# A change to a kernel

A Trainium2 kernel in raw Bass. Each change is traced through the code before it is run; then its result is given, and at the end why.

## The inputs

From the reference program:

~~~python
D_MODEL = 1024
BATCH = 1
SEQ = 256
DEPTH = 2
N_HEADS = 16
N_KV_HEADS = 4
HEAD_DIM = D_MODEL // N_HEADS
KV_GROUP = N_HEADS // N_KV_HEADS
QKV_DIM = (N_HEADS + 2 * N_KV_HEADS) * HEAD_DIM
SCALE = HEAD_DIM ** -0.5
GRID_W = 64
ROPE_THETA = 10000.0
ROPE_AXIS_DIM = HEAD_DIM // 2
Q_BLOCK = 128
WINDOW = 128
N_MIXERS = 2
N_REL_BUCKETS = 32
REL_MAX_DIST = 128
N_GROUPS = 4
EXPERTS_PER_GROUP = 4
N_EXPERTS = N_GROUPS * EXPERTS_PER_GROUP
TOP_K_IN_GROUP = 2
D_EXPERT = D_MODEL // 2
NORM_EPS = 1e-6
NEG_INF = -1e30
kernel_name = 'hybrid_axial_window_gqa_hier_moe_encoder'
_drawn_inputs = setup_inputs
def setup_inputs(seed: int = 0) -> dict:
    key = jax.random.key(seed)
    ks = jax.random.split(key, 16)
    f32 = jnp.float32
    nrm = lambda k, shape, scale: jax.random.normal(k, shape, f32) * scale
    return {
        'x': nrm(ks[0], (BATCH, SEQ, D_MODEL), 1.0),
        'ln_mix': 1.0 + nrm(ks[1], (DEPTH, D_MODEL), 0.02),
        'w_qkv': nrm(ks[2], (DEPTH, D_MODEL, QKV_DIM), D_MODEL ** -0.5),
        'q_norm': 1.0 + nrm(ks[3], (DEPTH, HEAD_DIM), 0.02),
        'k_norm': 1.0 + nrm(ks[4], (DEPTH, HEAD_DIM), 0.02),
        'w_o': nrm(ks[5], (DEPTH, N_HEADS * HEAD_DIM, D_MODEL), (N_HEADS * HEAD_DIM) ** -0.5),
        'rel_bias': nrm(ks[6], (N_HEADS, N_REL_BUCKETS), 0.5),
        'sinks': nrm(ks[7], (DEPTH // N_MIXERS, N_HEADS), 0.5),
        'ln_ffn': 1.0 + nrm(ks[8], (DEPTH, D_MODEL), 0.02),
        'w_group': nrm(ks[9], (DEPTH, D_MODEL, N_GROUPS), D_MODEL ** -0.5),
        'w_expert': nrm(ks[10], (DEPTH, D_MODEL, N_EXPERTS), D_MODEL ** -0.5),
        'w1': nrm(ks[11], (DEPTH, N_EXPERTS, D_MODEL, D_EXPERT), D_MODEL ** -0.5),
        'w3': nrm(ks[12], (DEPTH, N_EXPERTS, D_MODEL, D_EXPERT), D_MODEL ** -0.5),
        'w2': nrm(ks[13], (DEPTH, N_EXPERTS, D_EXPERT, D_MODEL), D_EXPERT ** -0.5),
    }
def setup_inputs(seed=0):
    import zlib
    import numpy as np
    out = dict(_drawn_inputs(seed))
    spreads = {}
    factors = {'ln_mix': 8.0, 'q_norm': 3.485, 'k_norm': 8.0, 'sinks': 8.0}
    for name, (base, spread) in spreads.items():
        noise = np.random.default_rng([zlib.crc32(name.encode()), seed]).standard_normal(out[name].shape)
        drawn = base * np.exp(spread * noise) if base else spread * noise
        out[name] = __import__('jax').numpy.asarray(drawn.astype(out[name].dtype))
    for name, factor in factors.items():
        out[name] = (out[name] * factor).astype(out[name].dtype)
    return out
~~~

## The kernel

This version passes the check below. Parts that the changes do not touch are left out, as marked.

~~~python
from contextlib import ExitStack
import concourse.bass as bass
import numpy as np
from concourse import mybir
F32 = mybir.dt.float32
I32 = mybir.dt.int32
ALU = mybir.AluOpType
ACT = mybir.ActivationFunctionType
AX = mybir.AxisListType.X
P = 128
D = 1024
SEQ = 256
TT = SEQ // P
KB = D // P
DEPTH = 2
HEADS, KV_HEADS, HD = 16, 4, 64
NQ, NKV = HEADS * HD, KV_HEADS * HD
QKV = NQ + 2 * NKV
SCALE = HD ** -0.5
EPS = 1e-6
NEG = -1e30
WINDOW = 128
BUCKETS = 32
GROUPS, PER_GROUP = 4, 4
EXPERTS = GROUPS * PER_GROUP
DE = 512
FB = DE // P
PAIRS = EXPERTS // 2
SLOTS = 64
ROUNDS = SEQ // SLOTS
UNIT = 4096
# ... lines 32 to 38 stand in the diff
    before = (i[:, None] < i[None, :]).astype(np.float32)
    slot = np.broadcast_to(np.arange(SLOTS, dtype=np.float32), (P, SLOTS))
    group = np.broadcast_to(np.arange(EXPERTS, dtype=np.float32) // PER_GROUP, (P, EXPERTS))
    half = HD // 4
    freqs = np.float32(10000.0) ** (-(np.arange(half, dtype=np.float32) * np.float32(2.0) / np.float32(HD // 2)))
    pos = np.arange(SEQ)
# ... lines 45 to 48 left out
    rel = np.arange(REL) - (SEQ - 1)
    n = np.abs(rel)
    nb = BUCKETS // 2
# ... lines 52 to 55 left out
    spread = np.zeros((BUCKETS + 1, REL), np.float32)
    spread[bucket, np.arange(REL)] = 1.0 / SCALE
    spread[BUCKETS, n > WINDOW] = 1.0 / SCALE
    return table, spread
def encoder(nc, x, ln_mix, w_qkv, q_norm, k_norm, w_o, rel_bias, sinks, ln_ffn, w_group, w_expert,
            w1, w3, w2, table, spread, out):
    with ExitStack() as ctx:
        def sb(name, shape, dt=F32):
            return ctx.enter_context(nc.sbuf_tensor(name, shape, dt))
        def sem(name):
            return ctx.enter_context(nc.semaphore(name))
        x_sb = sb("x_sb", [P, TT, D])
        ring = sb("ring", [P, 6, UNIT])
        attw = sb("attw", [P, 5, UNIT])
        work = sb("work", [P, UNIT])
# ... lines 71 to 73 left out
        ropet = sb("ropet", [P, 2, 2, TT, HD])
        wr = sb("wr", [P, KB, LOGITS])
        gqk = sb("gqk", [P, DEPTH, 2, HD])
        gains = sb("gains", [P, 2 * DEPTH, KB])
        sink = sb("sink", [P, HEADS])
        stat = sb("stat", [P, 70])
        posm = sb("posm", [P, TT, EXPERTS])
        comb = sb("comb", [P, TT, EXPERTS])
        flag = sb("flag", [P, DEPTH], I32)
        ps = ctx.enter_context(nc.psum_tensor("ps", [P, 8, 512], F32))
        bias_dram = nc.dram_tensor("bias_rows", (HEADS, REL), F32, kind="Internal").ap()
# ... lines 85 to 87 left out
        before, o = consts[:, o:o + P], o + P
# ... lines 89 to 91 left out
        def ring_w13(which, e):
            return ring[:, 2 * which + e, :].rearrange("p (k f) -> p k f", k=KB)
        def ring_w2(e):
            return ring[:, 4 + e, :].rearrange("p (k f) -> p k f", k=FB)
        wqkv = [attw[:, u, :].rearrange("p (k f) -> p k f", k=KB) for u in range(3)]
        wo = attw[:, 3:5, :].rearrange("p u f -> p (u f)").rearrange("p (b f) -> p b f", b=KB)
        pair1_w13 = [[attw[:, 2 * which + e, :].rearrange("p (k f) -> p k f", k=KB) for e in range(2)] for which in range(2)]
        pair1_w2 = [attw[:, 4, :].rearrange("p (k f) -> p k f", k=FB), ring_w2(1)]
        kn = attw[:, 0, 0:512].rearrange("p (t c) -> p t c", t=TT)
        vv = attw[:, 0, 512:1024].rearrange("p (t c) -> p t c", t=TT)
        kT = attw[:, 0, 1024:1536].rearrange("p (a t) -> p a t", a=2)
        qn = attw[:, 0, 1536:2560].rearrange("p (b c) -> p b c", b=2)
        qT = attw[:, 1, 0:2048].rearrange("p (a t j q) -> p a t j q", a=2, t=TT, j=4)
        prob = attw[:, 1, 2048:4096].rearrange("p (b h k) -> p b h k", b=4, h=2)
        pT = attw[:, 2, :].rearrange("p (b c t q) -> p b c t q", b=2, c=2, t=TT)
        xT = work[:, 0:2048].rearrange("p (k t) -> p k t", k=KB)
# ... lines 108 to 119 stand in the diff
        hT = work[:, 2560:3072].rearrange("p (k s) -> p k s", k=FB)
        pcT = work[:, 3072:3328].rearrange("p (t c) -> p t c", t=TT)
        pg = work[:, 3328:3584].rearrange("p (t e s) -> p t e s", t=TT, e=2)
        pc = work[:, 3584:3840].rearrange("p (t e s) -> p t e s", t=TT, e=2)
        rt = [work[:, 2048 + 64 * n:2112 + 64 * n] for n in range(14)]
        top_at = work[:, 3840:3840 + 8 * 2 * TT].bitcast(mybir.dt.uint32)
        ssq, ms, root, rstd = stat[:, 0:2], stat[:, 2:4], stat[:, 4:6], stat[:, 6:8]
        ms_r2 = stat[:, 8:10]
        hs, hm, hr, hrq = (stat[:, 10 + 8 * n:18 + 8 * n] for n in range(4))
        mx, nb, sm, sd, se, rc, rs = (stat[:, 42 + 4 * n:46 + 4 * n].rearrange("p (b h) -> p b h", b=2) for n in range(7))
# ... lines 130 to 136 stand in the diff
        bias_landed = [sem(f"bias_landed{b}") for b in range(4)]
        consts_set, gains_turned, gains_ready = sem("consts_set"), sem("gains_turned"), sem("gains_ready")
        bias_made, bias_copied, rope_ready = sem("bias_made"), sem("bias_copied"), sem("rope_ready")
        squared, ms_ready, root_ready, rstd_ready = sem("squared"), sem("ms_ready"), sem("root_ready"), sem("rstd_ready")
        xt_done, xt_copied = sem("xt_done"), sem("xt_copied")
        qkv_done, sq_done, hms_ready, hroot_ready = sem("qkv_done"), sem("sq_done"), sem("hms_ready"), sem("hroot_ready")
        qkn_ready, turned, turn_copied = sem("qkn_ready"), sem("turned"), sem("turn_copied")
        scored, max_ready, exp_done, p_ready = sem("scored"), sem("max_ready"), sem("exp_done"), sem("p_ready")
        pt_done, pt_copied, pv_done, o_copied = sem("pt_done"), sem("pt_copied"), sem("pv_done"), sem("o_copied")
        wo_done, attn_added = sem("wo_done"), sem("attn_added")
        logits_done, exp_in, exp_out, sel_ready = sem("logits_done"), sem("exp_in"), sem("exp_out"), sem("sel_ready")
        pos_done, routed, flag_ready = sem("pos_done"), sem("routed"), sem("flag_ready")
        moe_out_dve, moe_out_act = sem("moe_out_dve"), sem("moe_out_act")
        dve_step, act_step = sem("dve_step"), sem("act_step")
        class MoeSems:
            def __init__(self, tag, credit):
                self.pg_built = sem(tag + "pg_built")
                self.pc_built = sem(tag + "pc_built")
                self.gathered = sem(tag + "gathered")
                self.xg_copied = sem(tag + "xg_copied")
                self.pc_turned = sem(tag + "pc_turned")
                self.pct_copied = sem(tag + "pct_copied")
                self.w1_used = sem(tag + "w1_used")
                self.w3_used = sem(tag + "w3_used")
                self.silu_done = sem(tag + "silu_done")
                self.h_ready = sem(tag + "h_ready")
                self.ht_done = sem(tag + "ht_done")
                self.ht_copied = sem(tag + "ht_copied")
                self.w2_used = sem(tag + "w2_used")
                self.y0_copied = sem(tag + "y0_copied")
                self.y1_copied = sem(tag + "y1_copied")
                self.scattered = sem(tag + "scattered")
                self.credit = credit
        main = MoeSems("m_", 0)
        extra = [MoeSems(f"x{L}_", 1) for L in range(DEPTH)]
        extra_landed = [sem(f"extra_landed{L}") for L in range(DEPTH)]
        pair1_landed = [sem(f"pair1_landed{u}") for u in range(5)]
# ... lines 174 to 176 left out
        w2v = w2.rearrange("l e (k p) f -> l e p k f", p=P)
        def more_rounds(eng, L):
            eng.wait_ge(flag_ready, L + 1)
            return eng.value_load(flag[0:1, L:L + 1], min_val=0, max_val=1) > 0
        block = ctx.enter_context(nc.Block())
        @block.sync
# ... lines 183 to 189 stand in the diff
                    sp.dma_start(wo[HD * c:HD * c + HD, 4 * a:4 * a + 4, :], wov[c, :, a]).then_inc(wo_landed, 16)
            def load_unit(L, pair, u, landed, dst=None):
                view = (w1v, w3v, w2v)[u // 2]
                if dst is None:
                    dst = ring_w2(u % 2) if u >= 4 else ring_w13(u // 2, u % 2)
                sp.dma_start(dst, view[L, 2 * pair + u % 2]).then_inc(landed, 16)
            def load_when_free(L, pair, done):
                for u in range(6):
                    if u == 0:
                        sp.wait_ge(main.w1_used, done)
                    if u == 2:
                        sp.wait_ge(main.w3_used, done)
                    if u == 4:
# ... lines 203 to 210 stand in the diff
            sp.dma_start(bias_dram, bias_rows).then_inc(bias_written, 16)
            load_wqkv(0, 2)
            for a in range(2):
                load_wo(0, a)
            for u in range(6):
# ... lines 216 to 222 stand in the diff
                load_unit(L, 1, 3, pair1_landed[3], pair1_w13[1][1])
                load_unit(L, 1, 4, pair1_landed[4], pair1_w2[0])
                sp.wait_ge(main.w1_used, n + 1)
                load_unit(L, 2, 0, ring_landed[0])
                load_unit(L, 2, 1, ring_landed[1])
                sp.wait_ge(main.w3_used, n + 1)
                load_unit(L, 2, 2, ring_landed[2])
                load_unit(L, 2, 3, ring_landed[3])
                sp.wait_ge(main.w2_used, 2 * (n + 1))
                load_unit(L, 1, 5, ring_landed[5])
                load_unit(L, 2, 4, ring_landed[4])
                if L + 1 < DEPTH:
                    sp.wait_ge(main.w1_used, n + 2)
                    load_wqkv(L + 1, 0)
                    load_wqkv(L + 1, 1)
                    sp.wait_ge(main.w3_used, n + 2)
                    load_wqkv(L + 1, 2)
                    load_wo(L + 1, 0)
                sp.wait_ge(main.w2_used, 2 * (n + 2))
                load_unit(L, 2, 5, ring_landed[5])
                if L + 1 < DEPTH:
                    load_wo(L + 1, 1)
                with sp.Fori(3, PAIRS) as i:
                    load_when_free(L, i, n + i)
                with sp.If(more_rounds(sp, L)):
                    with sp.Fori(0, ROUNDS - 1) as r:
                        with sp.Fori(0, PAIRS) as i:
                            sp.wait_ge(extra[L].w2_used, r * (2 * PAIRS) + 2 * i + 1)
                            for u in range(6):
                                load_unit(L, i, u, extra_landed[L])
                    sp.wait_ge(extra[L].scattered, (ROUNDS - 1) * PAIRS)
                if L + 1 < DEPTH:
                    load_when_free(L + 1, 0, n + PAIRS)
            for tt in range(TT):
                if tt == 0:
                    sp.wait_ge(moe_out_dve, 2 * DEPTH)
                else:
                    sp.wait_ge(moe_out_act, 2 * DEPTH)
                sp.dma_start(out.rearrange("b (t p) d -> p (b t) d", p=P)[:, tt, :],
                             x_sb[:, tt, :]).then_inc(out_written, 16)
            sp.wait_ge(out_written, 16 * TT)
        @block.gpsimd
        def _(pool):
            def load_router(L):
                pool.dma_start(wr[:, :, 0:GROUPS], w_group[L].rearrange("(k p) g -> p k g", p=P)).then_inc(wr_landed, 16)
                pool.dma_start(wr[:, :, GROUPS:LOGITS], w_expert[L].rearrange("(k p) g -> p k g", p=P)).then_inc(wr_landed, 16)
            for L in range(DEPTH):
                for w, g in enumerate((q_norm, k_norm)):
                    pool.dma_start(gqk[:, L, w, :], g[L:L + 1, :].broadcast_to([P, HD])).then_inc(small_landed, 16)
            pool.dma_start(sink[:, :], sinks.broadcast_to([P, HEADS])).then_inc(small_landed, 16)
            load_router(0)
# ... lines 274 to 280 stand in the diff
                c, jj = b % 2, b // 2
                h = 8 * a + 4 * c + 2 * jj
                if u >= 4:
# ... lines 284 to 297 stand in the diff
                    if n == 0:
                        act.wait_ge(x_landed[tt], 16)
                    elif n % 2:
                        act.wait_ge(attn_added, 4 * (n // 2) + 2 * tt + 2)
                    else:
                        act.wait_ge(moe_out_dve, n)
# ... lines 304 to 306 left out
                    act.activation(square_dump, x_sb[:, tt, :], ACT.Square,
# ... lines 308 to 310 left out
            for L in range(DEPTH):
                square_x(2 * L)
                if L == 0:
                    act.wait_ge(bias_made, 1)
                    act.copy(bias_rows, ps[0:HEADS, 3, 0:REL]).then_inc(bias_copied, 1)
                for g in range(6):
                    nh = KV_HEADS if g < 2 else 8
                    act.wait_ge(qkv_done, 6 * L + g + 1)
# ... lines 319 to 324 left out
                    act.activation(sq[:, 0:nh * HD], ps[:, g, 0:nh * HD], ACT.Square).then_inc(sq_done, 1)
                    act.wait_ge(hms_ready, 6 * L + g + 1)
                    act.activation(hr[:, 0:nh], hm[:, 0:nh], ACT.Sqrt).then_inc(hroot_ready, 1)
                    if g == 3:
                        act.wait_ge(turned, 5 * L + 1)
                        act.copy(kT.rearrange("p a t -> p (a t)"), ps[:, 6, :]).then_inc(turn_copied, 1)
                    if g == 4:
                        act.wait_ge(turned, 5 * L + 2)
                        act.copy(qT[:, 0, 0].rearrange("p j q -> p (j q)"), ps[:, 7, :]).then_inc(turn_copied, 1)
                for n, (a, tt) in enumerate(((0, 1), (1, 0), (1, 1))):
                    act.wait_ge(turned, 5 * L + 3 + n)
                    act.copy(qT[:, a, tt].rearrange("p j q -> p (j q)"), ps[:, 6 + n % 2, :]).then_inc(turn_copied, 1)
                def copy_probs(u):
                    s, b = divmod(u, 4)
# ... lines 339 to 345 stand in the diff
                    act.wait_ge(max_ready, DUOS * L + u + 1)
                    if u >= 4:
                        act.wait_ge(pt_done, DUOS * L + u - 3)
                    for h in range(2):
                        src, scale = (ps[:, u % 4, 256 * h:256 * h + 256], SCALE) if L == 0 else (prob[:, u % 4, h, :], 1.0)
                        last = act.activation(prob[:, u % 4, h, :], src, ACT.Exp, bias=nb[:, u % 2, h:h + 1],
                                              scale=scale, accum_out=sm[:, u % 2, h:h + 1])
# ... lines 353 to 360 stand in the diff
                    act.wait_ge(exp_in, 2 * L + n + 1)
                    if n == 0:
                        act.activation(rt[8][:, 0:TT * GROUPS], rt[8][:, 0:TT * GROUPS], ACT.Exp).then_inc(exp_out, 1)
                    else:
                        act.activation(rt[9][:, 0:TT], rt[9][:, 0:TT], ACT.Exp).then_inc(exp_out, 1)
                def moe_pair(m, R, i):
# ... lines 367 to 383 left out
                for half in range(2):
                    act.copy(x_sb[:, 1, 512 * half:512 * half + 512], ps[:, 2 + half, :]).then_inc(moe_out_act, 1)
        @block.vector
        def _(dve):
            steps = [0]
            def step(ins):
                steps[0] += 1
                ins.then_inc(dve_step, 1)
                dve.wait_ge(dve_step, steps[0])
            dve.memset(ones[:, :], 1.0)
            dve.memset(rel_t[BUCKETS:BUCKETS + 1, :], NEG).then_inc(consts_set, 1)
            dve.wait_ge(gains_turned, 1)
            dve.tensor_copy(gains.rearrange("p n k -> p (n k)"), ps[:, 0, 0:2 * DEPTH * KB]).then_inc(gains_ready, 1)
            dve.tensor_copy(rel_t[0:BUCKETS, :], ps[0:BUCKETS, 0, 64:64 + HEADS]).then_inc(gains_ready, 1)
            def make_rotary_tables():
                dve.wait_ge(small_landed, SMALL)
                dve.wait_ge(table_landed, 16)
                for w in range(2):
                    g = gqk[:, 0, w, :].rearrange("p (a f s) -> p a f s", a=2, f=2)
                    for tt in range(TT):
                        for f in range(2):
                            dve.tensor_tensor(ropet[:, w, 0, tt, :].rearrange("p (a f s) -> p a f s", a=2, f=2)[:, :, f, :],
                                              g[:, :, f, :], rope_raw[:, 0, tt], ALU.mult)
                            ins = dve.scalar_tensor_tensor(
                                ropet[:, w, 1, tt, :].rearrange("p (a f s) -> p a f s", a=2, f=2)[:, :, f, :],
                                g[:, :, 1 - f, :], -1.0 if f == 0 else 1.0, rope_raw[:, 1, tt], ALU.mult, ALU.mult)
                ins.then_inc(rope_ready, 1)
# ... lines 411 to 418 left out
            def copy_xt(n, only=None):
                for tt in range(TT) if only is None else [only]:
                    for kh in range(2):
                        dve.wait_ge(xt_done, 4 * n + 2 * tt + kh + 1)
                        g = gains[:, n // 2 + DEPTH * (n % 2), 4 * kh:4 * kh + 4].unsqueeze(2).broadcast_to([P, 4, P])
                        dve.tensor_tensor(xT[:, 4 * kh:4 * kh + 4, P * tt:P * tt + P],
                                          ps[:, 4 + 2 * tt + kh, :].rearrange("p (k q) -> p k q", k=4), g,
                                          ALU.mult).then_inc(xt_copied, 1)
            def head_norm(L, g):
                tt, part = g % 2, g // 2
                nh = KV_HEADS if part == 0 else 8
                w = nh * HD
# ... lines 431 to 437 left out
                step(dve.tensor_tensor(heads(t0), heads(ps[:, g, :]), hs[:, 0:nh].unsqueeze(2).broadcast_to([P, nh, HD]), ALU.mult))
                if part == 0:
                    dve.wait_ge(qkv_done, 6 * L + 2)
                    dve.tensor_scalar(vv[:, tt, :], ps[:, g, 256:512], rstd[:, tt:tt + 1], None, ALU.mult)
                    dst = kn[:, tt, :].rearrange("p (h d) -> p h d", h=nh)
                    shaped = lambda ap: ap[:, 0:w].rearrange("p (h d) -> p h d", h=nh)
                else:
                    slot = 2 * (part - 1) + tt
                    if slot >= 2:
                        dve.wait_ge(turned, 5 * L + slot)
                    dst = qn[:, slot % 2, :].rearrange("p (j c d) -> p c j d", j=4, c=2)
                    shaped = lambda ap: ap[:, 0:w].rearrange("p (c j d) -> p c j d", j=4, c=2)
                which = 0 if part else 1
                if L == 0:
                    C, S = ropet[:, which, 0, tt, :], ropet[:, which, 1, tt, :]
                    step(dve.tensor_tensor(heads(t1), heads(t0), C.unsqueeze(1).broadcast_to([P, nh, HD]), ALU.mult))
                    split = lambda ap: ap[:, 0:w].rearrange("p (h a f s) -> p h a f s", h=nh, a=2, f=2)
                    Sf = S.rearrange("p (a f s) -> p a f s", a=2, f=2)
                    for f in range(2):
                        for a in range(2):
                            ins = dve.tensor_tensor(split(t2)[:, :, a, f, :], split(t0)[:, :, a, 1 - f, :],
                                                    Sf[:, a, f, :].unsqueeze(1).broadcast_to([P, nh, HD // 4]), ALU.mult)
                    step(ins)
                    dve.tensor_tensor(dst, shaped(t1), shaped(t2), ALU.add).then_inc(qkn_ready, 1)
                else:
                    gain = gqk[:, L, which, :]
                    if part:
                        for c in range(2):
                            ins = dve.tensor_tensor(dst[:, c], shaped(t0)[:, c], gain.unsqueeze(1).broadcast_to([P, 4, HD]), ALU.mult)
                    else:
                        ins = dve.tensor_tensor(dst, shaped(t0), gain.unsqueeze(1).broadcast_to([P, nh, HD]), ALU.mult)
                    ins.then_inc(qkn_ready, 1)
            def duo_max(L, u):
                bank = ps[:, u % 4, :].rearrange("p (h k) -> p h k", h=2)
                dve.wait_ge(scored, DUOS * L + u + 1)
                if L == 0:
                    step(dve.tensor_reduce(mx[:, u % 2, :], bank, AX, ALU.max))
                    dve.tensor_scalar(nb[:, u % 2, :], mx[:, u % 2, :], -SCALE, None, ALU.mult).then_inc(max_ready, 1)
                    return
                s, b = divmod(u, 4)
                h0 = 8 * (s % 2) + 4 * (b % 2) + 2 * (b // 2)
                dve.wait_ge(bias_landed[b], 16 * (s + 1))
# ... lines 480 to 486 stand in the diff
                dve.tensor_scalar(nb[:, u % 2, :], mx[:, u % 2, :], -1.0, None, ALU.mult).then_inc(max_ready, 1)
            def duo_scale(L, u):
                dve.wait_ge(exp_done, DUOS * L + u + 1)
                total = sm[:, u % 2, :]
                if L == 1:
                    step(dve.tensor_tensor(rs[:, u % 2, :], total, se[:, u % 2, :], ALU.add))
                    total = rs[:, u % 2, :]
                step(dve.reciprocal(rc[:, u % 2, :], total))
                for h in range(2):
                    ins = dve.tensor_scalar(prob[:, u % 4, h, :], prob[:, u % 4, h, :], rc[:, u % 2, h:h + 1], None, ALU.mult)
                ins.then_inc(p_ready, 1)
# ... lines 498 to 504 stand in the diff
            by_tile = lambda n, w: rt[n][:, 0:TT * w].rearrange("p (t w) -> p t w", t=TT)
            lg8, top_g, le, off, lm, top_e = (by_tile(0, 8), by_tile(1, 8), by_tile(2, E), by_tile(3, E), by_tile(4, E),
                                              by_tile(5, 8))
            oh1, sel, eg, e12 = by_tile(6, E), by_tile(7, E), by_tile(8, GROUPS), rt[9][:, 0:TT]
            oh2, sum_g, first_w, second_w, raw = by_tile(10, E), rt[11][:, 0:TT], rt[12][:, 0:TT], rt[12][:, 8:8 + TT], by_tile(13, E)
            at_g = top_at[:, 0:8 * TT].rearrange("p (t w) -> p t w", t=TT)
            at_e = top_at[:, 8 * TT:16 * TT].rearrange("p (t w) -> p t w", t=TT)
            def choose(L):
# ... lines 513 to 517 left out
                for vals, top, at in ((lg8, top_g, at_g), (lm, top_e, at_e)):
                    for tt in range(TT):
                        ins = dve.max(top[:, tt, :], vals[:, tt, :])
                    step(ins)
                    for tt in range(TT):
                        ins = dve.max_index(at[:, tt, :], top[:, tt, :], vals[:, tt, :])
                    step(ins)
                    if vals is lg8:
                        for tt in range(TT):
                            ins = dve.tensor_scalar(off[:, tt, :], group_no, at[:, tt, 0:1], NEG, ALU.not_equal, ALU.mult)
                        step(ins)
                        step(dve.tensor_tensor(lm, le, off, ALU.add))
                for tt in range(TT):
                    ins = dve.tensor_scalar(oh1[:, tt, :], slot_no[:, 0:E], at_e[:, tt, 0:1], None, ALU.is_equal)
                step(ins)
                for tt in range(TT):
                    ins = dve.scalar_tensor_tensor(sel[:, tt, :], slot_no[:, 0:E], at_e[:, tt, 1:2], oh1[:, tt, :],
                                                   ALU.is_equal, ALU.add)
                ins.then_inc(sel_ready, 1)
# ... lines 537 to 544 left out
            def place(L):
                dve.wait_ge(pos_done, L + 1)
                step(dve.scalar_tensor_tensor(posm[:, :, 0:E], ps[:, 7, 0:TT * E].rearrange("p (t w) -> p t w", t=TT),
                                              1.0, sel, ALU.add, ALU.mult))
                step(dve.tensor_scalar(posm[:, :, 0:E], posm[:, :, 0:E], -1.0, None, ALU.add))
# ... lines 550 to 565 left out
            def build_gather(m, pair):
                for tt in range(TT):
                    for e in range(2):
                        ins = dve.tensor_scalar(pg[:, tt, e, :], slot_no, column(posm, tt, 2 * pair + e), rstd[:, tt:tt + 1],
                                                ALU.is_equal, ALU.mult)
                ins.then_inc(m.pg_built, 1)
            def build_combine(m, pair):
                for tt in range(TT):
                    for e in range(2):
                        ins = dve.tensor_scalar(pc[:, tt, e, :], slot_no, column(posm, tt, 2 * pair + e),
                                                column(comb, tt, 2 * pair + e), ALU.is_equal, ALU.mult)
                ins.then_inc(m.pc_built, 1)
            def copy_gathered(L, m, n, half):
                dve.wait_ge(m.gathered, 2 * n + half + 1)
                g = gains[:, L + DEPTH, 4 * half:4 * half + 4].unsqueeze(2).broadcast_to([P, 4, P])
                dve.tensor_tensor(xg[:, 4 * half:4 * half + 4, :], ps[:, 7 - half, :].rearrange("p (k s) -> p k s", k=4), g,
                                  ALU.mult).then_inc(m.xg_copied, 1)
            def moe_pair(L, m, R, i, last=False):
                n = PAIRS * R + i
                if not last:
# ... lines 586 to 591 left out
                if not last:
# ... lines 593 to 595 left out
                if not last:
                    copy_gathered(L, m, n + 1, 1)
            def moe_round(L, m, R):
                for half in range(2):
                    copy_gathered(L, m, PAIRS * R, half)
                with dve.Fori(0, PAIRS - 1) as i:
                    moe_pair(L, m, R, i)
# ... lines 603 to 610 stand in the diff
                if L == 0:
                    make_rotary_tables()
                for g in range(6):
                    head_norm(L, g)
                for u in range(DUOS):
# ... lines 616 to 624 stand in the diff
                    dve.wait_ge(wo_done, 4 * L + n + 1)
                    xs = x_sb[:, tt, 512 * half:512 * half + 512]
                    dve.tensor_tensor(xs, xs, ps[:, n, :], ALU.add).then_inc(attn_added, 1)
                    if n == 3:
                        copy_xt(2 * L + 1, 0)
                mean_square(2 * L + 1)
# ... lines 631 to 638 left out
                with dve.If(more_rounds(dve, L)):
                    m = extra[L]
                    with dve.Fori(0, ROUNDS - 1) as r:
                        dve.tensor_scalar(posm[:, :, :], posm[:, :, :], -float(SLOTS), None, ALU.add).then_inc(m.pg_built, 1)
# ... lines 643 to 646 left out
                for half in range(2):
                    dve.tensor_copy(x_sb[:, 0, 512 * half:512 * half + 512], ps[:, half, :]).then_inc(moe_out_dve, 1)
        @block.tensor
        def _(pe):
            def turn_x(n, only=None):
                for tt in range(TT) if only is None else [only]:
                    if n == 0:
                        pe.wait_ge(x_landed[tt], 16)
# ... lines 655 to 660 left out
                    for kh in range(2):
                        for k in range(4):
                            c = (4 * kh + k) * P
                            last = pe.transpose(ps[:, 4 + 2 * tt + kh, P * k:P * k + P], x_sb[:, tt, c:c + P], ident)
                        last.then_inc(xt_done, 1)
            pe.wait_ge(table_landed, 16)
            pe.wait_ge(turn_landed, 48)
# ... lines 668 to 680 stand in the diff
                    if g in (4, 5):
# ... lines 682 to 689 stand in the diff
                    if g == 3:
                        pe.wait_ge(xt_copied, 8 * L + 4)
                        pe.wait_ge(qkn_ready, 6 * L + 2)
                        for a in range(2):
                            for t in range(TT):
                                last = pe.transpose(ps[:, 6, 256 * a + P * t:256 * a + P * t + P],
                                                    kn[:, t, P * a:P * a + P], ident)
                        last.then_inc(turned, 1)
                    if g == 4:
                        pe.wait_ge(qkn_ready, 6 * L + 3)
# ... lines 700 to 717 stand in the diff
                                             qT[HD * c:HD * c + HD, a, tt, 2 * jj + h, :],
                                             kT[HD * c:HD * c + HD, a, :], start=True, stop=True,
                                             tile_position=(HD * c, 0))
                            if h:
                                last.then_inc(scored, 1)
                def turn_probs(u):
                    pe.wait_ge(p_ready, DUOS * L + u + 1)
                    if u >= 2:
                        pe.wait_ge(pt_copied, DUOS * L + u - 1)
                    for t in range(TT):
                        for h in range(2):
# ... lines 729 to 762 stand in the diff
                for n in range(4):
                    tt, half = divmod(n, 2)
                    pe.matmul(ps[:, n, :], ident, x_sb[:, tt, 512 * half:512 * half + 512], start=True, stop=True)
                pe.wait_ge(xt_copied, 8 * L + 8)
                pe.wait_ge(wr_landed, 32 * (L + 1))
                for tt in range(TT):
                    for k in range(KB):
                        last = pe.matmul(ps[:, 6, LOGITS * tt:LOGITS * tt + LOGITS], xT[:, k, P * tt:P * tt + P], wr[:, k, :],
                                         start=(k == 0), stop=(k == KB - 1))
                last.then_inc(logits_done, 1)
                pe.wait_ge(sel_ready, L + 1)
                sel = rt[7][:, 0:TT * EXPERTS].rearrange("p (t w) -> p t w", t=TT)
                E = EXPERTS
# ... lines 776 to 780 left out
                def gather(m, half):
                    for k in range(4):
                        c = (4 * half + k) * P
                        for tt in range(TT):
                            last = pe.matmul(ps[:, 7 - half, P * k:P * k + P], x_sb[:, tt, c:c + P],
                                             pg[:, tt].rearrange("p e s -> p (e s)"), start=(tt == 0), stop=(tt == TT - 1))
                    last.then_inc(m.gathered, 1)
                def scatter(m, n):
                    pe.wait_ge(m.y0_copied, n)
                    pe.wait_ge(m.y1_copied, n)
                    for tt in range(TT):
                        for half in range(2):
                            last = pe.matmul(ps[:, 2 * tt + half, :], pcT[:, tt, :], y_sb[:, 512 * half:512 * half + 512],
                                             start=False, stop=False, skip_group_check=True)
                    last.then_inc(m.scattered, 1)
                def moe_pair(m, R, i, built, landed, w13=ring_w13, w2=ring_w2, first=False, last_pair=False):
                    n = PAIRS * R + i
                    pe.wait_ge(m.xg_copied, 2 * n + 2)
                    for which, used in ((0, m.w1_used), (1, m.w3_used)):
                        landed(2 * which)
                        landed(2 * which + 1)
                        for k in range(KB):
                            for e in range(2):
                                last = pe.matmul(ps[SLOTS * e:SLOTS * e + SLOTS, 6 + which, :],
                                                 xg[:, k, SLOTS * e:SLOTS * e + SLOTS], w13(which, e)[:, k, :],
                                                 start=(k == 0), stop=(k == KB - 1), tile_position=(0, SLOTS * e))
                        last.then_inc(used, 1)
# ... lines 808 to 810 left out
                    for k in range(FB):
                        last = pe.transpose(ps[:, 6, P * k:P * k + P], h_sb[:, P * k:P * k + P], ident)
                    last.then_inc(m.ht_done, 1)
# ... lines 814 to 817 left out
                    for tt in range(TT):
                        last = pe.transpose(ps[:, 5, P * tt:P * tt + P], pc[:, tt].rearrange("p e s -> p (e s)"), ident)
                    last.then_inc(m.pc_turned, 1)
# ... lines 821 to 823 left out
                    for half in range(2):
                        for k in range(FB):
                            for e in range(2):
                                last = pe.matmul(ps[SLOTS * e:SLOTS * e + SLOTS, 4 + half, :],
                                                 hT[:, k, SLOTS * e:SLOTS * e + SLOTS],
                                                 w2(e)[:, k, 512 * half:512 * half + 512],
                                                 start=(k == 0), stop=(k == FB - 1), tile_position=(0, SLOTS * e))
                        last.then_inc(m.w2_used, 1)
# ... lines 832 to 873 left out
_INS = ["x", "ln_mix", "w_qkv", "q_norm", "k_norm", "w_o", "rel_bias", "sinks", "ln_ffn", "w_group", "w_expert",
        "w1", "w3", "w2"]
def kernel(**inputs):
# ... lines 877 to 881 left out
    for name, a in [(n, np.ascontiguousarray(inputs[n])) for n in _INS] + [("table", table), ("spread", spread)]:
        arrays[f"in_{name}_dram"] = a
        args.append(nc.dram_tensor(f"in_{name}_dram", a.shape, mybir.dt.from_np(a.dtype), kind="ExternalInput").ap())
# ... lines 885 to 888 left out
~~~

## The check

Each version is built for the chip and then run in the instruction-level simulator with its race detector on. The run must end, and the outputs must be finite and agree with the reference within bounds. A version can fail by a data race, a semaphore race, a deadlock, NaN or inf, wrong values, a read of memory that it has not written, or a refusal by the build. The simulator fills memory that was never written with NaN and refuses most reads of bytes that still belong to an earlier tile. The race detector takes semaphore waits and drains, with what follows from them, as order. Queue order serves between TensorE's matmuls and transposes, except in the row-tile case below; on another engine it does not order a compute instruction's write after an earlier compute instruction's read, whatever the distance. It also counts as data races, when nothing orders them, two engines on one PSUM bank and 32-partition quadrant, reads included; two matmuls from different row tiles of one tiling mode into one bank and quadrant; and two Pool instructions in which different Q7 cores both read or both write the same 16 partitions, the cores being counted from each operand's start partition. A wait on an engine's compute instruction covers its earlier compute instructions. Most reads of SBUF or PSUM bytes last written under another tensor's name are refused, padding included.

## Change 1, to the kernel above

~~~diff
--- before.py
+++ after.py
@@ -32,7 +32,8 @@
 LOGITS = GROUPS + EXPERTS
 REL = 2 * SEQ
 STEPS = 2 * TT
-DUOS = 4 * STEPS
+SLICES = 2 * STEPS
+DUOS = 2 * SLICES
 def shape_constants():
     i = np.arange(P)
     ident = np.eye(P, dtype=np.float32)
@@ -108,12 +109,13 @@
         oT = work[:, 0:2048].rearrange("p (b t) -> p b t", b=KB)
         t0, t1, t2, sq = (work[:, 2048 + 512 * n:2560 + 512 * n] for n in range(4))
         square_dump = work[:, 2048:3072]
-        bias_sb = work[:, 2048:4096].rearrange("p (b h k) -> p b h k", b=4, h=2)
+        bias_sb = [attw[:, 0, 2560 + 512 * b:3072 + 512 * b].rearrange("p (h k) -> p h k", h=2) for b in range(3)]
+        bias_sb.append(ropet.rearrange("p w c t d -> p (w c t d)").rearrange("p (h k) -> p h k", h=2))
         bias_rows = work[0:HEADS, 3072:3584]
         spread_sb = work[0:BUCKETS + 1, 3584:4096]
         gain_rows = work[0:2 * DEPTH * KB, 0:128]
         rel_rows = work[0:HEADS, 128:128 + BUCKETS]
-        rel_t = work[0:BUCKETS + 1, 192:192 + HEADS]
+        rel_t = posm[0:BUCKETS + 1, 0, :]
         xg = work[:, 0:1024].rearrange("p (k s) -> p k s", k=KB)
         y_sb = work[:, 1024:2048]
         h_sb = work[:, 2048:2560]
@@ -130,7 +132,8 @@
         x_landed = [sem(f"x_landed{tt}") for tt in range(TT)]
         table_landed, small_landed = sem("table_landed"), sem("small_landed")
         turn_landed, spread_landed, wr_landed = sem("turn_landed"), sem("spread_landed"), sem("wr_landed")
-        qkvw_landed = [sem(f"qkvw_landed{u}") for u in range(3)]
+        wkv_landed = [sem(f"wkv_landed{kh}") for kh in range(2)]
+        wq_landed = [sem(f"wq_landed{a}") for a in range(2)]
         wo_landed = sem("wo_landed")
         ring_landed = [sem(f"ring_landed{u}") for u in range(6)]
         bias_written, out_written = sem("bias_written"), sem("out_written")
@@ -183,7 +186,12 @@
         def _(sp):
             def load_wqkv(L, u):
                 c = (NQ, 0, 512)[u]
-                sp.dma_start(wqkv[u], w_qkv[L].rearrange("(k p) f -> p k f", p=P)[:, :, c:c + 512]).then_inc(qkvw_landed[u], 16)
+                src = w_qkv[L].rearrange("(k p) f -> p k f", p=P)[:, :, c:c + 512]
+                if u == 0:
+                    for kh in range(2):
+                        sp.dma_start(wqkv[u][:, 4 * kh:4 * kh + 4, :], src[:, 4 * kh:4 * kh + 4, :]).then_inc(wkv_landed[kh], 16)
+                else:
+                    sp.dma_start(wqkv[u], src).then_inc(wq_landed[u - 1], 16)
             def load_wo(L, a):
                 wov = w_o[L].rearrange("(a c j d) f -> c d a j f", a=2, c=2, j=4)
                 for c in range(2):
@@ -203,8 +211,10 @@
                         sp.wait_ge(main.w2_used, 2 * done)
                     load_unit(L, pair, u, ring_landed[u])
             xv = x.rearrange("b (t p) d -> p (b t) d", p=P)
-            for tt in range(TT):
-                sp.dma_start(x_sb[:, tt, :], xv[:, tt, :]).then_inc(x_landed[tt], 16)
+            sp.dma_start(x_sb[:, 0, :], xv[:, 0, :]).then_inc(x_landed[0], 16)
+            sp.dma_start(gain_rows[0:DEPTH * KB, :], ln_mix.rearrange("l (k p) -> (l k) p", p=P)).then_inc(turn_landed, 16)
+            sp.dma_start(rel_rows, rel_bias).then_inc(turn_landed, 16)
+            sp.dma_start(x_sb[:, 1, :], xv[:, 1, :]).then_inc(x_landed[1], 16)
             load_wqkv(0, 0)
             load_wqkv(0, 1)
             sp.wait_ge(bias_copied, 1)
@@ -216,7 +226,7 @@
                 load_unit(0, 0, u, ring_landed[u])
             for L in range(DEPTH):
                 n = PAIRS * L
-                sp.wait_ge(pv_done, STEPS * (L + 1))
+                sp.wait_ge(pv_done, SLICES * (L + 1))
                 for u in range(3):
                     load_unit(L, 1, u, pair1_landed[u], pair1_w13[u // 2][u % 2])
                 sp.wait_ge(wo_done, 4 * (L + 1))
@@ -274,7 +284,8 @@
             pool.wait_ge(logits_done, 1)
             load_router(1)
             pool.wait_ge(bias_written, 16)
-            pool.wait_ge(qkn_ready, 6 * DEPTH)
+            pool.wait_ge(qkv_done, 6 * (DEPTH - 1) + 2)
+            pool.wait_ge(qkn_ready, 6 * (DEPTH - 1))
             for u in range(DUOS):
                 s, b = divmod(u, 4)
                 tt, a = divmod(s, 2)
@@ -284,14 +295,12 @@
                     pool.wait_ge(max_ready, DUOS + u - 3)
                 start = h * REL + P - P * tt
                 tile = bass.AP(tensor=bias_dram.tensor, offset=start, ap=[[1, P], [REL, 2], [1, SEQ]])
-                pool.dma_start(bias_sb[:, b], tile).then_inc(bias_landed[b], 16)
+                pool.dma_start(bias_sb[b], tile).then_inc(bias_landed[b], 16)
         @block.scalar
         def _(act):
             act.dma_start(consts[:, :], table).then_inc(table_landed, 16)
-            for n, g in enumerate((ln_mix, ln_ffn)):
-                act.dma_start(gain_rows[n * DEPTH * KB:(n + 1) * DEPTH * KB, :],
-                              g.rearrange("l (k p) -> (l k) p", p=P)).then_inc(turn_landed, 16)
-            act.dma_start(rel_rows, rel_bias).then_inc(turn_landed, 16)
+            act.dma_start(gain_rows[DEPTH * KB:2 * DEPTH * KB, :],
+                          ln_ffn.rearrange("l (k p) -> (l k) p", p=P)).then_inc(turn_landed, 16)
             act.dma_start(spread_sb, spread).then_inc(spread_landed, 16)
             def square_x(n):
                 for tt in range(TT):
@@ -339,7 +348,7 @@
                     c, jj = b % 2, b // 2
                     act.wait_ge(pt_done, DUOS * L + u + 1)
                     if s >= 2:
-                        act.wait_ge(pv_done, STEPS * L + s - 1)
+                        act.wait_ge(pv_done, SLICES * L + u // 2 - 3)
                     act.copy(pT[:, s % 2, c, :, 256 * jj:256 * jj + 256],
                              ps[:, 4 + u % 2, :].rearrange("p (t q) -> p t q", t=TT)).then_inc(pt_copied, 1)
                 for u in range(DUOS):
@@ -353,8 +362,9 @@
                     if L == 1:
                         last = act.activation(se[:, u % 2, :], sd[:, u % 2, :], ACT.Exp)
                     last.then_inc(exp_done, 1)
-                    if u:
-                        copy_probs(u - 1)
+                    if u >= 2:
+                        copy_probs(u - 2)
+                copy_probs(DUOS - 2)
                 copy_probs(DUOS - 1)
                 square_x(2 * L + 1)
                 for n in range(2):
@@ -480,7 +490,7 @@
                 if u >= 4:
                     dve.wait_ge(pt_done, DUOS * L + u - 3)
                 for h in range(2):
-                    ins = dve.tensor_tensor_reduce(prob[:, b, h, :], bank[:, h, :], bias_sb[:, b, h, :], SCALE,
+                    ins = dve.tensor_tensor_reduce(prob[:, b, h, :], bank[:, h, :], bias_sb[b][:, h, :], SCALE,
                                                    sink[:, h0 + h:h0 + h + 1], ALU.add, ALU.max, mx[:, u % 2, h:h + 1])
                 step(ins)
                 step(dve.tensor_tensor(sd[:, u % 2, :], sink[:, h0:h0 + 2], mx[:, u % 2, :], ALU.subtract))
@@ -498,7 +508,7 @@
                 dve.wait_ge(p_ready, DUOS * L + u + 1)
             def copy_o(L, s):
                 tt, a = divmod(s, 2)
-                dve.wait_ge(pv_done, STEPS * L + s + 1)
+                dve.wait_ge(pv_done, SLICES * L + 2 * s + 2)
                 dve.tensor_copy(oT[:, 4 * a:4 * a + 4, P * tt:P * tt + P],
                                 ps[:, 6 + s % 2, :].rearrange("p (j q) -> p j q", j=4)).then_inc(o_copied, 1)
             E = EXPERTS
@@ -603,8 +613,6 @@
                 moe_pair(L, m, R, PAIRS - 1, last=True)
             for L in range(DEPTH):
                 mean_square(2 * L)
-                if L == 0:
-                    dve.wait_ge(bias_made, 1)
                 copy_xt(2 * L)
                 inverse_rms(2 * L)
                 step(dve.scalar_tensor_tensor(ms_r2, rstd, 1.0 / HD, rstd, ALU.mult, ALU.mult))
@@ -616,9 +624,10 @@
                     duo_max(L, u)
                     if u:
                         duo_scale(L, u - 1)
-                    if u >= 6 and u % 4 == 2:
-                        copy_o(L, u // 4 - 1)
+                    if u >= 8 and u % 4 == 0:
+                        copy_o(L, u // 4 - 2)
                 duo_scale(L, DUOS - 1)
+                copy_o(L, STEPS - 2)
                 copy_o(L, STEPS - 1)
                 for n in range(4):
                     tt, half = divmod(n, 2)
@@ -668,13 +677,14 @@
             ng = 2 * DEPTH * KB
             pe.transpose(ps[:, 0, 0:ng], gain_rows, ident[0:ng, 0:ng])
             pe.transpose(ps[0:BUCKETS, 0, 64:64 + HEADS], rel_rows, ident[0:HEADS, 0:HEADS]).then_inc(gains_turned, 1)
-            pe.wait_ge(gains_ready, 2)
-            pe.wait_ge(consts_set, 1)
-            pe.wait_ge(spread_landed, 16)
-            pe.matmul(ps[0:HEADS, 3, 0:REL], rel_t, spread_sb, start=True, stop=True).then_inc(bias_made, 1)
             for L in range(DEPTH):
                 order = ident if L == 0 else flip
                 turn_x(2 * L)
+                if L == 0:
+                    pe.wait_ge(gains_ready, 2)
+                    pe.wait_ge(consts_set, 1)
+                    pe.wait_ge(spread_landed, 16)
+                    pe.matmul(ps[0:HEADS, 3, 0:REL], rel_t, spread_sb, start=True, stop=True).then_inc(bias_made, 1)
                 for g in range(6):
                     part, tt = divmod(g, 2)
                     pe.wait_ge(xt_copied, 8 * L + 2 * tt + 2)
@@ -682,8 +692,11 @@
                         pe.wait_ge(xt_copied, 8 * L + 4)
                     if L == 0 and g == 3:
                         pe.wait_ge(bias_copied, 1)
-                    pe.wait_ge(qkvw_landed[part], 16 * (L + 1))
+                    if part:
+                        pe.wait_ge(wq_landed[part - 1], 16 * (L + 1))
                     for k in range(KB):
+                        if part == 0 and k % 4 == 0:
+                            pe.wait_ge(wkv_landed[k // 4], 16 * (L + 1))
                         last = pe.matmul(ps[:, g, :], xT[:, k, P * tt:P * tt + P], wqkv[part][:, k, :],
                                          start=(k == 0), stop=(k == KB - 1))
                     last.then_inc(qkv_done, 1)
@@ -700,18 +713,21 @@
                         for j in range(4):
                             last = pe.transpose(ps[:, 7, P * j:P * j + P], qn[:, 0, P * j:P * j + P], order)
                         last.then_inc(turned, 1)
-                for n in range(3):
-                    pe.wait_ge(qkn_ready, 6 * L + 4 + n)
-                    pe.wait_ge(turn_copied, 5 * L + 1 + n)
+                def turn_q(n):
+                    pe.wait_ge(qkn_ready, 6 * L + 3 + n)
+                    pe.wait_ge(turn_copied, 5 * L + n)
                     for j in range(4):
-                        last = pe.transpose(ps[:, 6 + n % 2, P * j:P * j + P], qn[:, (n + 1) % 2, P * j:P * j + P], order)
+                        last = pe.transpose(ps[:, 7 - n % 2, P * j:P * j + P], qn[:, n % 2, P * j:P * j + P], order)
                     last.then_inc(turned, 1)
-                pe.wait_ge(turn_copied, 5 * L + 5)
-                def scores(s, jj):
-                    tt, a = divmod(s, 2)
-                    n = DUOS * L + 4 * s + 2 * jj
-                    if s:
-                        pe.wait_ge(exp_done, n - 2) if L == 0 else pe.wait_ge(max_ready, n - 2)
+                def scores(v):
+                    tt, a, jj = v // 4, v // 2 % 2, v % 2
+                    if v < 2:
+                        pe.wait_ge(turn_copied, 5 * L + 2)
+                        pe.wait_ge(qkn_ready, 6 * L + 2 + 2 * v)
+                    else:
+                        pe.wait_ge(exp_done if L == 0 else max_ready, DUOS * L + 2 * v - 2)
+                    if v == 2:
+                        pe.wait_ge(turn_copied, 5 * L + 5)
                     for h in range(2):
                         for c in range(2):
                             last = pe.matmul(ps[:, 2 * jj + c, 256 * h:256 * h + 256],
@@ -729,34 +745,46 @@
                             q0 = 256 * t + P * h
                             last = pe.transpose(ps[:, 4 + u % 2, q0:q0 + P], prob[:, u % 4, h, P * t:P * t + P], order)
                     last.then_inc(pt_done, 1)
-                def weigh(s):
-                    tt, a = divmod(s, 2)
-                    pe.wait_ge(pt_copied, DUOS * L + 4 * s + 4)
+                def weigh(v):
+                    s, jj = divmod(v, 2)
+                    a = s % 2
+                    pe.wait_ge(pt_copied, DUOS * L + 2 * v + 2)
                     if s >= 2:
                         pe.wait_ge(o_copied, STEPS * L + s - 1)
                     for t in range(TT):
                         for c in range(2):
                             kv = HD * (2 * a + c)
-                            last = pe.matmul(ps[HD * c:HD * c + HD, 6 + s % 2, :], vv[:, t, kv:kv + HD],
-                                             pT[:, s % 2, c, t, :], start=(t == 0), stop=(t == TT - 1),
-                                             tile_position=(0, HD * c))
+                            last = pe.matmul(ps[HD * c:HD * c + HD, 6 + s % 2, 256 * jj:256 * jj + 256],
+                                             vv[:, t, kv:kv + HD], pT[:, s % 2, c, t, 256 * jj:256 * jj + 256],
+                                             start=(t == 0), stop=(t == TT - 1), tile_position=(0, HD * c))
                     last.then_inc(pv_done, 1)
-                scores(0, 0)
-                scores(0, 1)
-                for s in range(STEPS):
-                    for b in range(4):
-                        turn_probs(4 * s + b)
-                        if b % 2 and s + 1 < STEPS:
-                            scores(s + 1, b // 2)
-                    weigh(s)
-                pe.wait_ge(wo_landed, 64 * (L + 1))
-                pe.wait_ge(o_copied, STEPS * (L + 1))
-                for n in range(4):
+                def project(n):
                     tt, half = divmod(n, 2)
                     for b in range(KB):
                         last = pe.matmul(ps[:, n, :], oT[:, b, P * tt:P * tt + P], wo[:, b, 512 * half:512 * half + 512],
                                          start=(b == 0), stop=(b == KB - 1))
                     last.then_inc(wo_done, 1)
+                turn_q(1)
+                scores(0)
+                turn_q(2)
+                scores(1)
+                turn_q(3)
+                for v in range(SLICES):
+                    turn_probs(2 * v)
+                    turn_probs(2 * v + 1)
+                    if v + 2 < SLICES:
+                        scores(v + 2)
+                    if v:
+                        weigh(v - 1)
+                pe.wait_ge(wo_landed, 64 * (L + 1))
+                pe.wait_ge(exp_done if L == 0 else max_ready, DUOS * (L + 1))
+                pe.wait_ge(o_copied, STEPS * L + 2)
+                project(0)
+                weigh(SLICES - 1)
+                project(1)
+                pe.wait_ge(o_copied, STEPS * (L + 1))
+                for n in range(2, 4):
+                    project(n)
                     if n == 2:
                         turn_x(2 * L + 1, 0)
                 turn_x(2 * L + 1, 1)
~~~

### Trace

1. The hunks, in diff order.
 - SLICES = 8; DUOS stays 16.
 - `bias_sb` moves from work 2048:4096 to three 512-float pieces of attw unit 0 (2560:4096), plus all of `ropet`. `rel_t` moves from work to `posm[0:33, 0, :]`.
 - `qkvw_landed` becomes `wkv_landed[2]` and `wq_landed[2]`; the kv load is split by k half.
 - SP now issues the ln_mix and rel_rows loads; ACT keeps ln_ffn.
 - `pv_done` counts slices (8 a layer). The pool's bias waits change.
 - `copy_probs` lags two duos. `copy_o` waits 2s+2 and runs later.
 - DVE loses `wait_ge(bias_made, 1)` before `copy_xt(0)`.
 - PE moves the bias matmul, with its three waits, behind `turn_x(0)`.
 - `turn_q`, `scores(v)`, `weigh(v)` and `project(n)` replace the step-sized schedule.

2. Loads. `turn_landed` still gets three DMAs (rows 0:16, rows 16:32, rel_rows), and PE waits 48. For part 0, k=0 and k=4 wait `wkv_landed[0]` and `[1]` at 16(L+1); parts 1 and 2 wait `wq_landed[0]` and `[1]`. Every weight slice is covered.

3. `bias_sb` bytes. 2560+3*512 = 4096, the end of unit 0; qn ends at 2560. `ropet` holds 2*2*2*64 = 512 floats. Does the layer-1 DMA hit wqkv[0] still being read? `qkv_done` 8 means that g=0 and g=1 of layer 1 are finished. Does it hit `ropet` still being read? It is read only under `L == 0`, before increment 6 of `qkn_ready`, and the pool waits 6. Reuse of a slot waits `max_ready` DUOS+u-3. The later pair-1 load of unit 0 waits `pv_done` 16, which follows every `duo_max`. Closed.

4. `rel_t` in posm. Row 32 comes from the memset and rows 0:32 from the tensor_copy, both under the name posm. PE waits `consts_set` 1 and `gains_ready` 2. `place(0)` overwrites posm after `pos_done`, a later PE instruction than the bias matmul. `spread_sb` shares bytes with `sq`, which ACT writes only after `bias_made`. Closed.

5. `turn_q` and banks. n=1 needs qkn 6L+4 and turn_copied 5L+1, bank 6; n=2 needs 6L+5 and 5L+2, bank 7; n=3 needs 6L+6 and 5L+3, bank 6. ACT copies from 6, 7, 6 on turned 5L+3, 5L+4 and 5L+5. The slots qn 1, 0, 1 match.

6. `scores`. v=0 writes banks 0 and 1 after qkn 6L+2, the end of g=0 and g=1; v=1 writes banks 2 and 3 after 6L+4. Both need kT and qT[0,0], which turn_copied 5L+2 covers. v=2 reuses banks 0 and 1 after duos 0 and 1 are done (count 2) and waits turn_copied 5L+5. v=7 waits 12, duos 10 and 11 among them, its last bank users. Row tiles c=0 and c=1 write different banks.

7. `weigh`. v waits pt_copied 2v+2: v=0 gives 2, v=7 gives 16. For jj=1 `start` clears the bits of the whole bank, as the Trainium skill's PSUM page says, but jj=0 has finished and its data stay. The c column tiles lie in different quadrants. pT reuse waits u//2-3: u=8 gives 1, slice 0, the same columns; u=15 gives 4, slice 3. Closed.

8. Could the lag deadlock? ACT at u=4 runs exp 4 and then copy 2. Exp 4 needs scores(2), which follows turn_probs(1). turn_probs(4) needs copy 2. DVE at u=8 waits `pv_done` 2 from weigh(1), issued after turn_probs(5) (p_ready 6, produced at DVE u=6) and scores(4) (exp_done 6). At u=12 it waits for weigh(3), which needs p_ready 10 and copy 7. weigh(6) needs o_copied 2, produced at u=12. At the end copy_o(2) waits 6 and copy_o(3) waits 8, which weigh(7) gives without any wait on copy_o(3). No cycle.

9. `project`. project(0) and project(1) read the tt=0 columns of oT, written by copy_o(0) and copy_o(1): o_copied 2. Banks 0 to 3 are free at exp_done or max_ready 16(L+1). project(2) and project(3) wait all four copies. Closed.

10. The removed DVE wait. What did `bias_made` order? For the old `rel_t` it kept xT from overwriting work 192:208; that need is gone, and `gain_rows` and `rel_rows` are covered by `gains_turned`. But `copy_xt(0)` also reads `gains`, which DVE itself wrote: `dve.tensor_copy(gains..., ps[:, 0, ...]).then_inc(gains_ready, 1)`. Which wait on DVE covers that write now? Formerly `bias_made` did: PE waited `gains_ready` 2 before the bias matmul. Now PE runs `turn_x(0)` first, and `gains_ready` only after it.

11. `copy_xt(0)` waits `xt_done` 1. That increment follows table, turn and x landings and PE transposes, none of them behind `gains_ready`. `mean_square(0)` comes between with its body left out; its input comes from ACT squares, whose printed wait at n=0 is `x_landed`. No printed line on DVE waits `gains_ready` or steps before `copy_xt(0)`. The Trainium skill's VectorE page says that the DRAIN does not make a same-engine read after write safe; an intervening op may hide the stale read in practice. The check counts waits and drains as order, however, and this code wraps many of its other dependent DVE operations in `step`.

12. Forecast. Schedule, banks and counts close. The standing fault is the read of `gains` in the first `copy_xt`, ordered with its write by nothing printed once `bias_made` is gone. It occurs on every schedule unless the omitted `mean_square` body waits on an earlier DVE instruction. A data race is the likely first failure.

Verdict before the run: it fails with a data race (chance of passing: 36 in 100).

### Result

The version failed with a data race.

~~~text
RaceCondition: Single-core race (core 0)
READ(gains) without proper synchronization with prior op WRITE(gains) which is DVE instruction #3, but this READ is only synchronized with DVE instructions through #0.
Prior Instruction I-843 : DVE TensorCopy wait:S[gains_turned]>=1 out=[dt.float32@gains_set:[[32, 128], [1, 32]]] in=[dt.float32@ps_set:[[4096, 128], [1, 32]]]  update:S[gains_ready]++1
Current Instruction I-848 : DVE TensorTensor wait:S[xt_done]>=1 out=[dt.float32@work_set:[[4096, 128], [256, 4], [1, 128]]] in=[dt.float32@ps_set+2048:[[4096, 128], [1, 512]], dt.float32@gains_set:[[32, 128], [1, 4], [0, 128]]] op=AluOpType.mult  update:S[xt_copied]++1
~~~

## Trying a fix

Steps 10 to 12 found this fault: the removed `bias_made` wait. The message names the `gains` TensorCopy, DVE instruction #3, and `copy_xt(0)`'s TensorTensor, synchronized only through #0. A DVE wait for both `gains_ready` increments supplies the order without delaying `copy_xt` for the bias matmul.

~~~diff
--- before.py
+++ after.py
@@ -614,4 +614,6 @@
             for L in range(DEPTH):
                 mean_square(2 * L)
+                if L == 0:
+                    dve.wait_ge(gains_ready, 2)
                 copy_xt(2 * L)
                 inverse_rms(2 * L)
~~~

Both increments are made by DVE before this point and depend only on `gains_turned`, so the wait cannot deadlock. It orders the write of `gains`, and that of `rel_t` in `posm`, before every later DVE instruction. The count 2 is the total, so no increment is left uncounted. The remaining risk is a second fault in the new attention schedule or in the moved `bias_sb`, neither yet reached by the run; the counts recounted there agree. Chance of passing: 80 in 100.

The patched version passed the check.

The run confirms that `dve.wait_ge(gains_ready, 2)` completes the change; the patched version was not run on a chip. The patch cures the fault, and the new schedule and buffers stay whole. The reported pair needs the first increment alone. Count 2 also makes the first `copy_xt` wait for the `rel_t` copy, which that pair does not need.

## Why change 1 failed

The message and the stated check give the deciding rule: queue order does not order a later DVE read after an earlier DVE write. The VectorE page of the Trainium skill agrees that the DRAIN does not make it safe. Before the change, PE's wait on `gains_ready` 2 ahead of the bias matmul, relayed by `bias_made`, protected the read.

On a chip (not run) harm is unlikely. The same page measured that one intervening DVE op removes the stale read, and the `rel_t` copy stands between the pair. That was measured on other instruction pairs, so the wait is still the sound order.

The trace in hindsight. The cause is the one forecast. Steps 10 and 11 decided it, and both hold. Step 11 rested partly on the omitted body of `mean_square`; "only synchronized with DVE instructions through #0" settles that nothing there orders the pair. The patched version adds one wait to the failing one, so the schedule, banks and buffers of steps 2 to 9 pass the check together, though no run tested any of those hunks alone. The 36 in 100 left for passing was high for a missing order that step 12 expected on every schedule, the left-out body being the one reserve.

To carry over. When a wait is removed because one buffer has moved, list every earlier read and write that it ordered, through other engines too, the waiting engine's own included, and find what now orders each later access that conflicts with one of them. Moving work on the engine that relayed the order calls for the same check.
